# Feed-forward phase: Strassen-type weight sums on the vector engine, done for two ring slots per instruction

A Trainium2 kernel in raw Bass, reviewed for correctness before it was run.

## The reference

~~~python
import jax, jax.numpy as jnp
from jax import lax
import numpy as np
D_MODEL = 2048
BATCH = 1
SEQ = 512
DEPTH = 1
SB_HEADS = 8
SB_HEAD_DIM = 128
SB_WIDTH = SB_HEADS * SB_HEAD_DIM
SB_BLOCK = 128
HG_HEADS = 8
HG_KEY_DIM = 128
HG_VAL_DIM = 128
HG_K_WIDTH = HG_HEADS * HG_KEY_DIM
HG_V_WIDTH = HG_HEADS * HG_VAL_DIM
HG_CHUNK = 64
IN_COLS = 3 * SB_WIDTH + 2 * HG_K_WIDTH + 2 * HG_V_WIDTH + 2 * D_MODEL
D_FF = 5632
CONV_WIDTH = 3
EPS = 1e-6
kernel_name = "hybrid_stickbreaking_hgrn2_convffn"
def rmsnorm(x, g):
    xf = x.astype(jnp.float32)
    y = xf * lax.rsqrt(jnp.mean(xf * xf, axis=-1, keepdims=True) + EPS)
    return (y * g.astype(jnp.float32)).astype(x.dtype)
def split_heads(a, n_heads):
    b, s, w = a.shape
    return a.reshape(b, s, n_heads, w // n_heads).transpose(0, 2, 1, 3)
def merge_heads(a):
    b, h, s, d = a.shape
    return a.transpose(0, 2, 1, 3).reshape(b, s, h * d)
def stick_breaking_attention(q, k, v):
    seq = q.shape[2]
    scale = SB_HEAD_DIM ** -0.5
    outs = []
    for blk in range(seq // SB_BLOCK):
        t0, t1 = blk * SB_BLOCK, (blk + 1) * SB_BLOCK
        qb = q[:, :, t0:t1].astype(jnp.float32)
        kb = k[:, :, :t1].astype(jnp.float32)
        z = jnp.einsum('bhtd,bhsd->bhts', qb, kb) * scale
        t_idx = t0 + jnp.arange(SB_BLOCK)[:, None]
        s_idx = jnp.arange(t1)[None, :]
        strict = s_idx < t_idx
        log_keep = jnp.where(strict, jax.nn.log_sigmoid(-z), 0.0)
        later = lax.cumsum(log_keep, axis=3, reverse=True) - log_keep
        log_w = jnp.where(strict, jax.nn.log_sigmoid(z) + later, -jnp.inf)
        w = jnp.exp(log_w)
        outs.append(jnp.einsum('bhts,bhsd->bhtd', w, v[:, :, :t1].astype(jnp.float32)))
    return jnp.concatenate(outs, axis=2).astype(v.dtype)
def hgrn2_chunkwise(q, k, v, log_f):
    b_, h_, seq, dk = q.shape
    dv = v.shape[-1]
    n_chunks = seq // HG_CHUNK
    def to_chunks(a):
        return jnp.moveaxis(a.astype(jnp.float32).reshape(b_, h_, n_chunks, HG_CHUNK, a.shape[-1]), 2, 0)
    qc, kc, vc, gc = to_chunks(q), to_chunks(k), to_chunks(v), to_chunks(log_f)
    causal = jnp.tril(jnp.ones((HG_CHUNK, HG_CHUNK), dtype=bool))[:, :, None]
    def step(state, inp):
        qi, ki, vi, gi = inp
        b = jnp.cumsum(gi, axis=2)
        o_inter = jnp.einsum('bhtd,bhde->bhte', qi * jnp.exp(b), state)
        diff = b[:, :, :, None, :] - b[:, :, None, :, :]
        decay = jnp.exp(jnp.where(causal, diff, -jnp.inf))
        scores = jnp.einsum('bhtd,bhsd,bhtsd->bhts', qi, ki, decay)
        o_intra = jnp.einsum('bhts,bhse->bhte', scores, vi)
        b_last = b[:, :, -1:, :]
        k_dec = ki * jnp.exp(b_last - b)
        new_state = jnp.exp(b_last[:, :, 0, :])[..., None] * state + jnp.einsum('bhsd,bhse->bhde', k_dec, vi)
        return new_state, o_inter + o_intra
    state0 = jnp.zeros((b_, h_, dk, dv), jnp.float32)
    _, o = lax.scan(step, state0, (qc, kc, vc, gc))
    return jnp.moveaxis(o, 0, 2).reshape(b_, h_, seq, dv)
def causal_depthwise_conv(a, w, bias):
    seq = a.shape[1]
    a_pad = jnp.pad(a, ((0, 0), (CONV_WIDTH - 1, 0), (0, 0)))
    out = bias
    for j in range(CONV_WIDTH):
        out = out + w[j] * a_pad[:, j:j + seq]
    return out
def setup_inputs(seed: int = 0) -> dict:
    key = jax.random.key(seed)
    ks = jax.random.split(key, 16)
    f32 = jnp.float32
    nrm = lambda k, shape, s: jax.random.normal(k, shape, f32) * s
    return {
        "x": nrm(ks[0], (BATCH, SEQ, D_MODEL), 1.0),
        "g_mix": 1.0 + nrm(ks[1], (DEPTH, D_MODEL), 0.02),
        "w_in": nrm(ks[2], (DEPTH, D_MODEL, IN_COLS), D_MODEL ** -0.5),
        "g_q": 1.0 + nrm(ks[3], (DEPTH, SB_HEAD_DIM), 0.02),
        "g_k": 1.0 + nrm(ks[4], (DEPTH, SB_HEAD_DIM), 0.02),
        "lb_logits": nrm(ks[5], (DEPTH + 1, HG_K_WIDTH), 0.5),
        "g_hg_out": 1.0 + nrm(ks[6], (DEPTH, HG_VAL_DIM), 0.02),
        "p_a": nrm(ks[7], (DEPTH, SB_WIDTH, D_MODEL), SB_WIDTH ** -0.5),
        "p_b": nrm(ks[8], (DEPTH, HG_V_WIDTH, D_MODEL), HG_V_WIDTH ** -0.5),
        "w_o": nrm(ks[9], (DEPTH, D_MODEL, D_MODEL), D_MODEL ** -0.5),
        "g_ffn": 1.0 + nrm(ks[10], (DEPTH, D_MODEL), 0.02),
        "w_up": nrm(ks[11], (DEPTH, D_MODEL, 2 * D_FF), D_MODEL ** -0.5),
        "conv_w": nrm(ks[12], (DEPTH, CONV_WIDTH, 2 * D_FF), CONV_WIDTH ** -0.5),
        "conv_b": nrm(ks[13], (DEPTH, 2 * D_FF), 0.02),
        "w_down": nrm(ks[14], (DEPTH, D_FF, D_MODEL), D_FF ** -0.5),
    }
def reference(x, g_mix, w_in, g_q, g_k, lb_logits, g_hg_out, p_a, p_b, w_o,
              g_ffn, w_up, conv_w, conv_b, w_down):
    splits = [SB_WIDTH, 2 * SB_WIDTH, 3 * SB_WIDTH,
              3 * SB_WIDTH + HG_K_WIDTH, 3 * SB_WIDTH + 2 * HG_K_WIDTH,
              3 * SB_WIDTH + 2 * HG_K_WIDTH + HG_V_WIDTH,
              3 * SB_WIDTH + 2 * HG_K_WIDTH + 2 * HG_V_WIDTH,
              3 * SB_WIDTH + 2 * HG_K_WIDTH + 2 * HG_V_WIDTH + D_MODEL]
    lower_bounds = jnp.cumsum(jax.nn.softmax(lb_logits.astype(jnp.float32), axis=0), axis=0)
    h = x
    for layer in range(DEPTH):
        u = rmsnorm(h, g_mix[layer])
        proj = u @ w_in[layer]
        sb_q, sb_k, sb_v, hg_q, hg_f, hg_i, hg_og, gate_a, gate_b = jnp.split(proj, splits, axis=-1)
        q = rmsnorm(split_heads(sb_q, SB_HEADS), g_q[layer])
        k = rmsnorm(split_heads(sb_k, SB_HEADS), g_k[layer])
        v = split_heads(sb_v, SB_HEADS)
        y_a = merge_heads(stick_breaking_attention(q, k, v))
        lb = lower_bounds[layer].reshape(1, HG_HEADS, 1, HG_KEY_DIM)
        f = lb + (1.0 - lb) * jax.nn.sigmoid(split_heads(hg_f, HG_HEADS).astype(jnp.float32))
        o_b = hgrn2_chunkwise(jax.nn.silu(split_heads(hg_q, HG_HEADS)), 1.0 - f,
                              split_heads(hg_i, HG_HEADS), jnp.log(f))
        o_b = rmsnorm(o_b, g_hg_out[layer])
        y_b = (merge_heads(o_b) * jax.nn.silu(hg_og.astype(jnp.float32))).astype(h.dtype)
        m = jax.nn.sigmoid(gate_a) * (y_a @ p_a[layer]) + jax.nn.sigmoid(gate_b) * (y_b @ p_b[layer])
        h = h + m @ w_o[layer]
        up = rmsnorm(h, g_ffn[layer]) @ w_up[layer]
        up = causal_depthwise_conv(up, conv_w[layer], conv_b[layer])
        gate, val = jnp.split(up, 2, axis=-1)
        h = h + (jax.nn.silu(gate) * val) @ w_down[layer]
    return h
_drawn_inputs = setup_inputs
def setup_inputs(seed=0):
    import zlib
    import numpy as np
    out = dict(_drawn_inputs(seed))
    spreads = {}
    factors = {'g_mix': 4.102,
     'g_q': 28.393,
     'g_k': 26.674,
     'lb_logits': 2.908,
     'g_hg_out': 8.0,
     'g_ffn': 13.263,
     'conv_b': 13.085}
    for name, (base, spread) in spreads.items():
        noise = np.random.default_rng([zlib.crc32(name.encode()), seed]).standard_normal(out[name].shape)
        drawn = base * np.exp(spread * noise) if base else spread * noise
        out[name] = __import__('jax').numpy.asarray(drawn.astype(out[name].dtype))
    for name, factor in factors.items():
        out[name] = (out[name] * factor).astype(out[name].dtype)
    return out
~~~

## The kernel before

This version passed the check below.

Parts that the change does not touch are left out, as marked.

~~~python
import numpy as np
import concourse.bass as bass
from concourse import mybir
F32 = mybir.dt.float32
F32R = mybir.dt.float32r
I32 = mybir.dt.int32
ALU = mybir.AluOpType
ACT = mybir.ActivationFunctionType
P = 128
SEQ = 512
DM = 2048
KT = DM // P
HEADS = 8
FF = 5632
FT = FF // P
EPS = 1e-6
SCALE = float(P) ** -0.5
MASKED = -(2.0 ** 100)
UK = 8
UC = UK * P
WSLOTS = 4
LEAD = 2
NB = SEQ // P
SUB = [2, 8, 32]
VC4 = 192
STAGE4 = SEQ + NB * VC4
HEAD_UNITS = 14
HEAD_TILES = 7
HEADS_PER_BODY = 2
# ... lines 30 to 33 left out
GROUP = 4
GATES = 2 * KT
GATE_TILES = 8
GATE_PAIRS = (GATES - GATE_TILES) // 2
PAIR_SLOTS = GATE_PAIRS * (KT // 2)
START_G = UNITS1
START_P = START_G + 2 * GATE_TILES
START2 = START_P + PAIR_SLOTS
RAWS, PLACES = 3, 3
START3 = START2 + UNITS2
START4 = START3 + UNITS3
HALF = SEQ // 2
KP = KT // 2
CYCLE = KP + GROUP
RING = 6
SC = 4 * P
WC = 7 * P
GROUPS_F = [[0, 1]] + [list(range(4 * g + 2, 4 * g + 6)) for g in range(10)] + [[FT - 2, FT - 1]]
STAGES, END_STAGES, END = 2, 8, 168
LAST = 2
XS = [(0, 1), (1, 2), (2, 3), (3, 4)] + [(k, k + 2) for k in range(4, KT, 2)]
WARM, HALVED = 14, 3
# ... lines 56 to 76 left out
TABLE = feed_forward_slots()
SLOTS = len(TABLE)
NPRE, NGATE, BATCH = 24, PAIR_SLOTS // 2, 12
LANES = 3
UPS = [sum(t[0] == "up" for t in TABLE[NPRE:n]) for n in range(SLOTS + 1)]
START_F = [TABLE.index(("up", f, 0)) for f in range(FT)]
assert [t[1] for t in TABLE[:NPRE]] == [f for f in range(3) for _ in range(KP)] and NPRE % RING == 0
assert SLOTS == 528
DOWNS = sorted((d, c) for t in TABLE if t[0] == "down" for c, d, _, _, last in t[1] if last)
assert END == min(part[1] for t in TABLE[START_F[-1] + CYCLE:] for part in t[1])
assert [d for d, c in DOWNS] == list(range((len(GROUPS_F) - 1) * KT + 8))
S4, A12, A22, A11, S1, S3, S2 = range(7)
B21, B22, B11, T1, T3, T2, T4 = range(7)
PRODUCTS = [(A11, B11, 0, 0), (S2, T2, 0, 1), (A12, B21, 1, 0), (S4, B22, 1, 1),
            (A22, T4, 2, 0), (S1, T1, 2, 1), (S3, T3, 3, 0)]
DVE_STEPS4 = 7
TILES_G = HEADS * HEAD_TILES
TILES2 = TILES_G + GATES
TILES3 = TILES2 + 2 * KT
ROW = [0, 512, 896, 1152, 1280]
P_MIX, P_FFN, P_CONV = 0, KT, 2 * KT
P_LB0 = P_CONV + 2 * FT * 4
P_LB1 = P_LB0 + HEADS
P_GQ = P_LB1 + HEADS
P_GK, P_GH = P_GQ + 1, P_GQ + 2
NPAR = P_GQ + 3
EXP_LN_SET, SIGMOID_SET = 6, 2
SUMSQ = [{2: "q", 4: "k", 21: "out"}, {6: "q", 7: "k", 21: "out"}]
T_UNITS = [5, 6, 8, 10, 11, 12, 14]
# ... lines 106 to 113 left out
def build_program(nc, x_t, wstream, wgates, wslots, wfirst, params, out_t):
    gates_dram = nc.dram_tensor("gates_scratch", (KT, 2, P, SEQ), F32, kind="Internal").ap()
    sums_dram = nc.dram_tensor("sums_scratch", (NGATE + NPRE, P, WC), F32, kind="Internal").ap()
    base = (nc.sbuf_base + 63) // 64 * 64
    T = SEQ * 4
# ... lines 119 to 122 left out
    w_hi = [sb(f"w_hi{j}", UC, 8 * UC * j + 4 * UC, F32R) for j in range(WSLOTS)]
    g_raw = [sb(f"g_raw{j}", WC, 4 * WC * j) for j in range(RAWS)]
    g_hi = [sb(f"g_hi{j}", WC, 4 * WC * (RAWS + 2 * j), F32R) for j in range(PLACES)]
    g_lo = [sb(f"g_lo{j}", WC, 4 * WC * (RAWS + 2 * j + 1), F32R) for j in range(PLACES)]
    assert 4 * WC * (RAWS + 2 * PLACES) <= 8 * WSLOTS * UC
    R1 = 12 * WSLOTS * UC
    R2 = R1 + 2 * KT * T
# ... lines 130 to 141 left out
    NZ = ROW[4]
# ... lines 143 to 151 left out
    NP = SEQ + SEQ // 2
    prod, prod_lo = sb("prod", NP, 32 * 1024), sb("prod_lo", NP, 32 * 1024, F32R)
    prod_hi = sb("prod_hi", NP, 32 * 1024 + 4 * NP, F32R)
    S = sb("S", NB * SEQ, at)
    cq = sb("cq", 6 * P, at + NB * T)
    kc = sb("kc", SEQ, at + NB * T + 4 * 6 * P)
    pre = sb("pre", SEQ, at + NB * T + 4 * 6 * P + T)
    suf = sb("suf", SEQ, at + NB * T + 4 * 6 * P + 2 * T)
    assert at + NB * T + 4 * 6 * P + 3 * T <= R4
    tile = [R4 + j * T for j in range(12)]
    qn, kn, v_in, v_tok = (sb(n, SEQ, tile[j]) for j, n in enumerate(("qn", "kn", "v_in", "v_tok")))
    sq, ms, rs, tmp, r_tok, og = (sb(n, SEQ, tile[4 + j]) for j, n in
                                  enumerate(("sq", "ms", "rs", "tmp", "r_tok", "og")))
    TOP = ROW[2]
    S_hi, S_lo = sb("S_hi", TOP, 40 * 1024, F32R), sb("S_lo", TOP, 40 * 1024 + 4 * TOP, F32R)
    v_hi2, v_lo2 = sb("v_hi2", 2 * P, 40 * 1024 + 8 * TOP, F32R), sb("v_lo2", 2 * P, tile[3], F32R)
    assert 8 * TOP + 8 * P <= 8 * 1024
    sq_lo = sb("sq_lo", SEQ, tile[4], F32R)
    sq_hi = sb("sq_hi", SEQ, 32 * 1024 + 8 * NP, F32R)
    t_at = [R3 + j * 4 * T for j in range(4)] + [32 * 1024, 40 * 1024, tile[0], tile[4]]
    t_hi = [sb(f"t_hi{j}", 2 * SEQ, a, F32R) for j, a in enumerate(t_at)]
    u_raw = [sb(f"u_raw{j}", 2 * SEQ, a) for j, a in enumerate(t_at)]
    t_lo = [sb(f"t_lo{j}", 2 * SEQ, a + 2 * T, F32R) for j, a in enumerate(t_at)]
    g_out = [sb(f"g_out{j}", SEQ, tile[10 + j]) for j in range(2)]
    g_in = [sb(f"g_in{j}", 2 * SEQ, tile[2 * j]) for j in range(2)]
    xr = [sb(f"xr{j}", SEQ, tile[j]) for j in range(2)]
    hb = [sb(f"hb{j}", SEQ, tile[10 + j]) for j in range(2)]
    c0 = R4 + 12 * T
    lmask = sb("lmask", 64 + len(SUB) * VC4, c0)
    c1 = c0 + 4 * (64 + len(SUB) * VC4)
    ident = sb("ident", P, c1)
    ntri_r = sb("ntri_r", P, c1 + 4 * P, F32R)
    nones_r = sb("nones_r", P, c1 + 8 * P, F32R)
    mask = sb("mask", P, c1 + 12 * P)
    ones_r = sb("ones_r", P, c1 + 20 * P, F32R)
    c1 += 24 * P
    K = 1024
    ring_at = [0, 7 * K, 14 * K, 21 * K, R1 + 46 * K, R1 + 53 * K]
    w4_raw = [sb(f"w4_raw{j}", WC, a) for j, a in enumerate(ring_at)]
    w4_lo = [sb(f"w4_lo{j}", WC, a, F32R) for j, a in enumerate(ring_at)]
    w4_hi = [sb(f"w4_hi{j}", WC, a + 4 * WC, F32R) for j, a in enumerate(ring_at)]
    VC = 7 * HALF
    kp_at = [R2 + 8 * VC * j for j in range(4)] + [32 * K, R1, R1 + 32 * K, R1 + 14 * K]
    v_hi = [sb(f"v_hi{j}", VC, a, F32R) for j, a in enumerate(kp_at)]
    v_lo = [sb(f"v_lo{j}", VC, a + 4 * VC, F32R) for j, a in enumerate(kp_at)]
    assert 32 * K + 8 * VC + T <= R1 and kp_at[3] + 8 * VC + 4 * T <= R4 and R1 + 64 * K == R2
    vr_at = [R4 - 4 * T, R4 - 2 * T, tile[2]]
    v_raw = [sb(f"v_raw{j}", 2 * SEQ, a) for j, a in enumerate(vr_at)]
    t_raw = sb("t_raw", 4 * HALF, c0)
    gu_sum, gv_sum, gg_sum = sb("gu_sum", HALF, c0), sb("gv_sum", HALF, c0 + T // 2), sb("gg_sum", SEQ, c0 + T)
    assert c0 + 2 * T <= c1
    s_at = [R1 + 28 * K, R1 + 60 * K, R4 - 4 * T, R4 - 2 * T] + [R4 + 2 * T * j for j in range(4)]
    s_hi = [sb(f"s_hi{j}", SEQ, a, F32R) for j, a in enumerate(s_at)]
    s_raw = [sb(f"s_raw{j}", SEQ, a + T) for j, a in enumerate(s_at)]
    s_lo = [sb(f"s_lo{j}", SEQ, a + T, F32R) for j, a in enumerate(s_at)]
    PAD = 2
    a_pad = [sb("a_gate", SEQ + PAD, tile[8]), sb("a_val", SEQ + PAD, tile[8] + T + 32)]
    y_gate, y_val = sb("y_gate", SEQ, tile[10] + 64), sb("y_val", SEQ, tile[11] + 64)
    stage = [sb(f"stage{j}", SEQ, c0 + 64 + T * j) for j in range(STAGES)]
    assert c0 + 64 + STAGES * T <= c1
    stage_end = [sb(f"stage_end{j}", SEQ, R2 + T * j) for j in range(END_STAGES)]
    part_sum = sb("part_sum", LAST * SEQ, R2 + T * END_STAGES)
    last_out = sb("last_out", LAST * SEQ, R2 + T * (END_STAGES + LAST))
    u_sum, v_sum, g_sum = sb("u_sum", HALF, 28 * K), sb("v_sum", HALF, 29 * K), sb("g_sum", SEQ, 30 * K)
    r_tok4 = sb("r_tok4", SEQ, 46 * K)
    c0 = c1
    ones = sb("ones", P, c0)
    c0 += 4 * P
    par = sb("par", NPAR, c0)
    c0 = (c0 + 4 * NPAR + 31) // 32 * 32
    lb = sb("lb", 4 * HEADS, c0)
    c0 += 16 * HEADS
    gq_s = sb("gq_s", 1, c0)
    wait_cell = sb("wait_cell", 1, c0 + 32)
    first_cell = sb("first_cell", 1, c0 + 64)
    c0 += 96
    assert base + c0 <= nc.sbuf_usable_end
    ntri, nones, nmask = (sb(n, P, tile[j]) for j, n in enumerate(("ntri", "nones", "nmask")))
    bank = [nc.alloc_psum_tensor(f"bank{j}", [P, SEQ], F32) for j in range(8)]
    Z = bank[2:6]
# ... lines 232 to 272 left out
    h_sq_ready, v_raw_ready, t_step, t_ready, v_hi_ready, v_ready = (
        sem("h_sq_ready"), sem("v_raw_ready"), sem("t_step"), sem("t_ready"), sem("v_hi_ready"), sem("v_ready"))
    w4_in = [sem(f"w4_in{j}") for j in range(RING)]
    w4_step, w4_sums, w4_hi_ready, w4_ready, slot_done = (
        sem("w4_step"), sem("w4_sums"), sem("w4_hi_ready"), sem("w4_ready"), sem("slot_done"))
    p1_ready, up_out, first_out, a_ready, dve4_step = (
        sem("p1_ready"), sem("up_out"), sem("first_out"), sem("a_ready"), sem("dve4_step"))
# ... lines 280 to 288 left out
    def cols(t, j, n=SEQ):
        return t[:, bass.ds(j * n, n)] if not isinstance(j, int) else t[:, j * n:(j + 1) * n]
    def col(t, j):
        return t[:, bass.ds(j, 1)] if not isinstance(j, int) else t[:, j:j + 1]
    def place(n):
        return n, n % RING, n // RING + 1
    def entry(n):
        return TABLE[n]
    def summed(n):
        return n < NPRE
    def is_up(n):
        return entry(n)[0] == "up"
    def exists(n):
        return n < SLOTS
    def stage_of(d):
# ... lines 304 to 316 left out
    def halves(t, m, c=SEQ):
        return t[:, 0:c].rearrange("p (g two r) -> p g two r", two=2, r=m)
    KINDS = [(1, 0, 96), (2, 96, 64), (3, 160, 32)]
    ROUND = [(0, 1), (2,)]
# ... lines 321 to 332 left out
    def gate_unit(k):
        return WSLOTS + START_P + KP * (k + 1)
    def blocks(t, j, n=1):
        return t[:, j * P:(j + n) * P]
    def part(t, j, n=1):
        return t[:, j * HALF:(j + n) * HALF]
    with nc.Block() as block:
        @block.sync
        def _(sp_):
            def load_unit(n, slot):
                sp_.dma_start(w_raw[slot][:, :], wstream[n, :, :]
                              if isinstance(n, int) else wstream[bass.ds(n, 1), :, :]
                              .rearrange("o p c -> (o p) c")).then_inc(w_in_slot[slot], 16)
            def load_slot(n, ring):
                sp_.dma_start(w4_raw[ring][:, 0:SC], wslots[n, :, :]
                              if isinstance(n, int) else wslots[bass.ds(n, 1), :, :]
                              .rearrange("o p c -> (o p) c")).then_inc(w4_in[ring], 16)
            HC = UC // 2
            def load_half(n, half):
# ... lines 352 to 398 left out
            for n in range(NPRE):
                if n < RING:
                    sp_.wait_ge(unit_done, WSLOTS + START4 - WSLOTS + min(n, WSLOTS - 1) + 1)
                else:
                    sp_.wait_ge(slot_done, n - RING + 1)
                sp_.dma_start(w4_raw[n % RING][:, :], sums_dram[NGATE + n, :, :]).then_inc(w4_in[n % RING], 16)
            with sp_.Fori(NPRE // RING, SLOTS // RING) as r:
                for ring in range(RING):
                    sp_.wait_ge(slot_done, r * RING + (ring + 1 - RING))
                    load_slot(r * RING + ring, ring)
            _, c = DOWNS[-LAST]
            d = max(d for d, c_ in DOWNS[:-LAST] if c_ >= c)
            for e in range(d + 1 - STAGES, d + 1):
                _, done, value = stage_of(e)
                sp_.wait_ge(done, value)
            sp_.wait_ge(slot_done, SLOTS - RING)
            sp_.dma_start(part_sum[:, :], out_t[:, c * SEQ:]).then_inc(part_sum_in, 16)
            sp_.wait_ge(last_ready, 1)
# ... lines 417 to 424 left out
        def _(pool):
# ... lines 426 to 452 left out
            def first_sums(stage_, batch):
# ... lines 454 to 456 left out
                for n in range(batch * BATCH, (batch + 1) * BATCH):
# ... lines 458 to 464 left out
                    if stage_ == 1:
                        pool.dma_start(at_(S1, 2), at_(A22, 2), accum_op=ALU.add).then_inc(done, 16)
                    if stage_ == 2:
                        pool.dma_start(at_(S2), at_(S1), accum_op=ALU.add).then_inc(done, 16)
                    if stage_ == 3:
                        pool.dma_start(at_(S4), at_(S2), accum_op=ALU.add).then_inc(done, 16)
            batches = (NGATE + NPRE) // BATCH
            for turn in range(batches + 3):
# ... lines 473 to 526 left out
        def _(act):
# ... lines 528 to 545 left out
            HC = UC // 2
# ... lines 547 to 551 left out
            XC = KT * SEQ // 4
# ... lines 553 to 593 left out
            def head_steps(i, hh, p):
# ... lines 595 to 632 left out
                if p == 7 + 3 * late:
# ... lines 634 to 636 left out
                    act.activation(later_hi[:, :], later[:, :], ACT.Copy).then_inc(later_hi_ready, 1)
                if p == 8 and not late:
                    values(1)
                if p == 9 + 3 * late:
# ... lines 641 to 681 left out
            def phase1_body(i):
                for hh in range(HEADS_PER_BODY):
                    for p in range(HEAD_UNITS):
                        split_ahead(0, i, BODY1, hh * HEAD_UNITS + p)
                        if not i == hh == 0:
                            head_steps(i, hh - 1, HEAD_UNITS + p)
                        head_steps(i, hh, p)
# ... lines 689 to 705 left out
            YC = GROUP * SEQ
# ... lines 707 to 730 left out
                    gate_hi(j + 2)
                else:
                    if j + 2 == PAIR_SLOTS:
                        act.wait_ge(w_ready, START2)
                    split_ahead(START_P, 0, 0, j)
                if j == 3:
                    high_sums(KP - 1)
                if j > PAIR_SLOTS - KP and j % 2 == 1:
                    y_high((j - (PAIR_SLOTS - KP)) // 2)
            gate_p1(GATE_PAIRS - 1)
            load_tables(SIGMOID_SET)
            with act.Fori(0, KT // 2) as i:
                for c in range(2):
                    for p in range(2):
                        split_ahead(START2, i, 2 * 2, 2 * c + p)
                        if p == 0:
                            act.wait_ge(gate_in[c], i * 16 + 16)
                            act.activation(g_in[c][:, :], g_in[c][:, :], ACT.Sigmoid).then_inc(gate_sig, 1)
                        if p == 1:
                            act.wait_ge(m_raw_ready, i * 2 + (c + 1))
                            act.activation(cols(m_hi, i * 2 + c), cols(m_raw, i * 2 + c),
                                           ACT.Copy).then_inc(m_hi_ready, 1)
            def tile3(c):
                i = c // 2
                act.wait_ge(tile_out, 2 + TILES3 + c + 1)
                if c % 2 == 0 and i >= 3:
                    act.wait_ge(v_ready, i - 2)
                at_ = SEQ * (1 - c % 2)
                act.activation(v_raw[i % 3][:, at_:at_ + SEQ], hb[c % 2][:, :], ACT.Copy,
                               scale=col(par, P_FFN + c)).then_inc(v_raw_ready, 1)
                act.activation(sq[:, :], hb[c % 2][:, :], ACT.Square).then_inc(h_sq_ready, 1)
            def hi_kp(i):
                act.wait_ge(t_ready, i + 1)
                act.activation(v_hi[i][:, 0:3 * HALF], v_raw[i % 3][:, 0:3 * HALF], ACT.Copy)
                act.activation(v_hi[i][:, 3 * HALF:VC], t_raw[:, :], ACT.Copy).then_inc(v_hi_ready, 1)
            def hi_slot(n):
                if exists(n):
                    at_, ring, loads = place(n)
                    if is_up(n) and not summed(n):
                        act.wait_ge(w4_sums, UPS[n] + 1)
                    else:
                        act.wait_ge(w4_in[ring], loads * 16)
                    width = WC if is_up(n) else SC
                    act.activation(w4_hi[ring][:, 0:width], w4_raw[ring][:, 0:width], ACT.Copy).then_inc(w4_hi_ready, 1)
            for i in range(KP - 1):
                for p in range(4):
                    split_ahead(START3, i, 4, p)
                    if p == 0 and 0 < i < 6:
                        hi_kp(i - 1)
                    if p % 2 == 1:
                        tile3(2 * i + p // 2)
            split_ahead(START3, KP - 1, 4, 0)
            split_ahead(START3, KP - 1, 4, 1)
            act.wait_ge(unit_done, WSLOTS + START4 - 2)
            hi_kp(5)
            hi_slot(0)
            hi_kp(6)
            hi_slot(1)
            tile3(KT - 2)
            hi_slot(2)
            def p1_copy(n, f):
                act.wait_ge(slot_done, place(n)[0] - n_since(n, f))
                if f > 1:
                    act.wait_ge(first_out, 1)
                    act.wait_ge(up_out, (f - 1))
                elif f > 0:
                    act.wait_ge(up_out, 1)
                b0 = 4 * (f == 1)
                act.activation(g_sum[:, 0:HALF], bank[b0][:, 0:HALF], ACT.Copy).then_inc(p1_ready, 1)
            def n_since(n, f):
                return n - (START_F[f] + KP)
            def conv_term(n, f, which):
                fn = f
                act.wait_ge(a_ready, fn * 2 + (which + 1))
                if f > 0:
                    act.wait_ge(s_raw_ready, fn)
                at_ = fn * 4 + (P_CONV + 4 * FT * which)
                act.activation((y_gate, y_val)[which][:, :], a_pad[which][:, PAD:PAD + SEQ], ACT.Identity,
                               scale=col(par, at_ + 2), bias=col(par, at_ + 3)).then_inc(conv_start, 1)
# ... lines 810 to 893 left out
        def _(dve):
# ... lines 895 to 908 left out
            XC = KT * SEQ // 4
            HC = UC // 2
# ... lines 911 to 985 left out
            def neighbours():
                X = halves(xl[:, 2 * STAGE4:2 * STAGE4 + SEQ], 1)
                F_, G_, Q, K = (halves(t, 1) for t in (pre, suf, qn, kn))
# ... lines 989 to 995 left out
            def decay(t, m, side, by, at_):
                t_, by_ = halves(t, m), halves(by, m)
                steps.did(dve.tensor_tensor(t_[:, :, side, :], t_[:, :, side, :],
                                            by_[:, :, at_, m - 1:m].broadcast_to((P, SEQ // (2 * m), m)), ALU.mult))
            def stage4(s):
                m = SUB[s]
                g = P // (4 * m)
                at_ = s * STAGE4
                V = xl[:, at_ + SEQ:at_ + STAGE4].rearrange("p (b c) -> p b c", b=NB)
                one, two, three_ = (V[:, :, o:o + w].rearrange("p b (g i r) -> p b g i r", g=g, r=m)
                                    for _, o, w in KINDS)
                F_, Q = (t[:, :].rearrange("p (b g f) -> p b g f", b=NB, g=g) for t in (pre, qn))
                def full(j):
                    return F_[:, :, :, (j + 1) * m - 1:(j + 1) * m].broadcast_to((P, NB, g, m))
                steps.did(dve.tensor_tensor(xl[:, at_:at_ + SEQ], kn[:, :], suf[:, :], ALU.mult))
                steps.did(dve.tensor_tensor(V[:, :, 0:96].rearrange("p b (g f) -> p b g f", g=g),
                                            Q[:, :, :, m:4 * m], F_[:, :, :, m:4 * m], ALU.mult))
                steps.wait()
                steps.did(dve.tensor_tensor(two[:, :, :, 1, :], one[:, :, :, 2, :], full(2), ALU.mult))
                steps.did(dve.tensor_tensor(two[:, :, :, 0, :], one[:, :, :, 1, :], full(1), ALU.mult))
                steps.wait(1)
                steps.did(dve.tensor_tensor(three_[:, :, :, 0, :], two[:, :, :, 1, :], full(1), ALU.mult))
                decay(suf, m, 0, pre, 1)
                steps.wait()
# ... lines 1020 to 1025 left out
            def select(rnd):
# ... lines 1027 to 1034 left out
                for s in ROUND[rnd]:
                    g = P // (4 * SUB[s])
                    for half in range(2):
                        for t, o, w in KINDS:
                            bk = stage_bank(s, 2 * half)[:, 0:2 * VC4].rearrange("p (b c) -> p b c", b=2)
                            put(sub_columns(s, t, half),
                                stage_mask(s, t).rearrange("p (g f) -> p g f", g=g).bitcast(I32)
                                .unsqueeze(1).broadcast_to((P, 2, g, w // g)),
                                bk[:, :, o:o + w].rearrange("p b (g f) -> p b g f", g=g),
                                rnd == 1 and half == 1 and t == KINDS[-1][0])
                if rnd == 0:
                    put(diagonal(1), lmask[:, 0:64].rearrange("p (j r) -> p j r", r=1).bitcast(I32)
                        .unsqueeze(1).broadcast_to((P, NB, 64, 1)),
                        misc_b[:, 0:256].rearrange("p (b j r) -> p b j r", b=NB, r=1), True)
            def select_diagonal():
                dve.copy_predicated(diagonal(0), ident[:, :].bitcast(I32).unsqueeze(1).broadcast_to((P, NB, P)),
                                    misc_a[:, :].rearrange("p (b t) -> p b t", b=NB)).then_inc(diagonal_taken, 1)
            def head_steps(i, hh, p):
# ... lines 1053 to 1086 left out
                if p == (5 if late else 1):
# ... lines 1088 to 1091 left out
                    if late:
                        take(2, v_in[:, :])
                if p == 3 and not late:
                    take(1, kn[:, :])
                    squares_lo("k")
# ... lines 1097 to 1106 left out
                if p == (8 if late else 5):
                    normed("k", kn[:, :], col(par, P_GK)).then_inc(qk_ready, 1)
                    if not late:
                        take(2, v_in[:, :])
                if p == 6 + 3 * late:
# ... lines 1112 to 1116 left out
                if p == 7 + 3 * late:
                    if not late:
                        take(3, pre[:, :])
                    dve.wait_ge(log1p_ready, per(1, 1))
# ... lines 1121 to 1206 left out
            def phase1_body(i):
                for hh in range(HEADS_PER_BODY):
                    for p in range(HEAD_UNITS):
                        split_ahead(0, i, BODY1, hh * HEAD_UNITS + p)
                        if not i == hh == 0:
                            head_steps(i, hh - 1, HEAD_UNITS + p)
                        head_steps(i, hh, p)
# ... lines 1214 to 1243 left out
            def gate_sums(j):
                w, u = g_raw[j % RAWS], j // 2
                dve.wait_ge(g_raw_in[j % RAWS], 16 * (j // RAWS + 1))
                dve.tensor_tensor(blocks(w, S1, 2).rearrange("p (a c) -> p a c", a=2),
                                  blocks(w, 0).unsqueeze(1).broadcast_to((P, 2, P)),
                                  blocks(w, A22, 2).rearrange("p (a c) -> p a c", a=2),
                                  ALU.add).then_inc(gw_step, 1)
                dve.wait_ge(gw_step, u * 2 + 1)
                dve.tensor_tensor(blocks(w, S2), blocks(w, S1), blocks(w, A11), ALU.add).then_inc(gw_step, 1)
                dve.wait_ge(gw_step, u * 2 + 2)
                dve.tensor_tensor(blocks(w, S4), blocks(w, A12), blocks(w, S2), ALU.add).then_inc(gw_sums, 1)
            def gate_lo(j):
                dve.wait_ge(w_hi_ready, START_P + j + 1)
                dve.tensor_tensor(g_lo[j % PLACES][:, :], g_raw[j % RAWS][:, :],
                                  g_hi[j % PLACES][:, :].bitcast(F32), ALU.subtract).then_inc(w_ready, 1)
            def gate_pair(k, q):
# ... lines 1260 to 1270 left out
                if q == 1:
                    dve.wait_ge(gate_stored[1], stores)
                    dve.wait_ge(gate_step, done + 2)
                    dve.tensor_tensor(g_out[1][:, :].rearrange("p (a c) -> p a c", a=2),
                                      gv_sum[:, :].unsqueeze(1).broadcast_to((P, 2, HALF)),
                                      bank[b0 + 2][:, :].rearrange("p (a c) -> p a c", a=2), ALU.add).then_inc(gate_step, 1)
                if q == 2:
# ... lines 1278 to 1284 left out
            YC = GROUP * SEQ
# ... lines 1286 to 1348 left out
                            dve.wait_ge(m_hi_ready, i * 2 + (c + 1))
                            dve.wait_ge(m_raw_ready, i * 2 + (c + 1))
                            dve.tensor_tensor(cols(m_lo, i * 2 + c), mr, cols(m_hi, i * 2 + c).bitcast(F32),
                                              ALU.subtract).then_inc(m_ready, 1)
            two_branches(0)
            with dve.Fori(1, KT // 2) as i:
                two_branches(i)
            steps.did(dve.memset(og[:, :], 0.0))
            steps.wait()
            acc0 = steps.n
            def tile3(c):
                j, i = c % 2, c // 2
                done = START3 + 2 * c + 2 if i < KP - 1 else START4 - 1 + j
                dve.wait_ge(xr_in[j], 16 * i + 16)
                if i > 0:
                    dve.wait_ge(h_stored[j], 16 * i)
                dve.wait_ge(unit_done, WSLOTS + done)
                dve.tensor_tensor(hb[j][:, :], bank[BANKS3[j]][:, :], xr[j][:, :], ALU.add).then_inc(tile_out, 1)
                dve.wait_ge(h_sq_ready, c + 1)
                steps.wait()
                steps.did(dve.tensor_tensor(og[:, :], og[:, :], sq[:, :], ALU.add))
            def t_sums(i):
                v = v_raw[i % 3]
                dve.wait_ge(v_raw_ready, 2 * i + 2)
                if i > 0:
                    dve.wait_ge(v_ready, i)
                dve.tensor_tensor(part(t_raw, 0), part(v, 3), part(v, 2), ALU.subtract).then_inc(t_step, 1)
                dve.tensor_tensor(part(t_raw, 1), part(v, 1), part(v, 3), ALU.subtract)
                dve.wait_ge(t_step, 2 * i + 1)
                dve.tensor_tensor(part(t_raw, 2), part(v, 1), part(t_raw, 0), ALU.subtract).then_inc(t_step, 1)
                dve.wait_ge(t_step, 2 * i + 2)
                dve.tensor_tensor(part(t_raw, 3), part(v, 0), part(t_raw, 2), ALU.subtract).then_inc(t_ready, 1)
            def lo_kp(i):
                dve.wait_ge(v_hi_ready, i + 1)
                dve.tensor_tensor(part(v_lo[i], 0, 3), part(v_raw[i % 3], 0, 3), part(v_hi[i], 0, 3).bitcast(F32),
                                  ALU.subtract)
                dve.tensor_tensor(part(v_lo[i], 3, 4), t_raw[:, :], part(v_hi[i], 3, 4).bitcast(F32),
                                  ALU.subtract).then_inc(v_ready, 1)
            def sums(n):
                if not exists(n) or not is_up(n) or summed(n):
                    return
                at_, ring, loads = place(n)
                u = UPS[n]
                w = w4_raw[ring]
                dve.wait_ge(w4_in[ring], loads * 16)
                dve.tensor_tensor(blocks(w, S1, 2).rearrange("p (a c) -> p a c", a=2),
                                  blocks(w, 0).unsqueeze(1).broadcast_to((P, 2, P)),
                                  blocks(w, A22, 2).rearrange("p (a c) -> p a c", a=2),
                                  ALU.add).then_inc(w4_step, 1)
                dve.wait_ge(w4_step, u * 2 + 1)
                dve.tensor_tensor(blocks(w, S2), blocks(w, S1), blocks(w, A11), ALU.add).then_inc(w4_step, 1)
                dve.wait_ge(w4_step, u * 2 + 2)
                dve.tensor_tensor(blocks(w, S4), blocks(w, A12), blocks(w, S2), ALU.add).then_inc(w4_sums, 1)
            def lo_slot(n):
                if exists(n):
                    at_, ring, loads = place(n)
                    width = WC if is_up(n) else SC
                    dve.wait_ge(w4_hi_ready, at_ + 1)
                    dve.tensor_tensor(w4_lo[ring][:, 0:width], w4_raw[ring][:, 0:width],
                                      w4_hi[ring][:, 0:width].bitcast(F32), ALU.subtract).then_inc(w4_ready, 1)
            for i in range(KP - 1):
                for p in range(4):
                    split_ahead(START3, i, 4, p)
                    if p % 2 == 1:
                        tile3(2 * i + p // 2)
                    if p == 1 and 0 < i < 6:
                        lo_kp(i - 1)
                    if p == 3 and i < 6:
                        t_sums(i)
            split_ahead(START3, KP - 1, 4, 0)
            split_ahead(START3, KP - 1, 4, 1)
            sums(0)
            lo_kp(5)
            t_sums(6)
            sums(1)
            lo_slot(0)
            lo_kp(6)
            tile3(KT - 2)
            sums(2)
            lo_slot(1)
            def combine(n, f):
                fn = f
                b0 = 4 * (f == 1)
                dve.wait_ge(p1_ready, fn + 1)
                dve.tensor_tensor(u_sum[:, :], bank[b0][:, HALF:SEQ], g_sum[:, 0:HALF],
                                  ALU.subtract).then_inc(dve4_step, 1)
                dve.wait_ge(dve4_step, fn * DVE_STEPS4 + 1)
                dve.tensor_tensor(v_sum[:, :], u_sum[:, :], bank[b0 + 3][:, 0:HALF],
                                  ALU.subtract).then_inc(dve4_step, 1)
                dve.scalar_tensor_tensor(out=g_sum[:, HALF:SEQ], in0=bank[b0 + 2][:, HALF:SEQ], scalar=-1.0,
                                         in1=u_sum[:, :], op0=ALU.mult, op1=ALU.subtract).then_inc(dve4_step, 1)
            def take_up(n, f):
# ... lines 1441 to 1443 left out
                dve.tensor_tensor(a_pad[1][:, PAD:PAD + SEQ].rearrange("p (a c) -> p a c", a=2),
                                  v_sum[:, :].unsqueeze(1).broadcast_to((P, 2, HALF)),
                                  bank[b0 + 2][:, :].rearrange("p (a c) -> p a c", a=2), ALU.add).then_inc(dve4_step, 1)
                dve.wait_ge(dve4_step, fn * DVE_STEPS4 + 3)
# ... lines 1448 to 1580 left out
        def _(pe):
# ... lines 1582 to 1588 left out
            def unit(n, slot, b, hi, lo, k0, first, last, ready=None, step=None, middle=None):
                pe.wait_ge(w_ready, n + 1)
                for kk in range(UK):
                    if middle is not None and kk == UK // 2:
                        middle()
                    if ready is not None and kk % step == 0:
                        pe.wait_ge(ready, (k0 + kk) // step + 1)
                    ins = three(bank[b][:, :], slot, kk, cols(hi, k0 + kk), cols(lo, k0 + kk),
# ... lines 1597 to 1653 left out
            def head_steps(i, hh, p):
# ... lines 1655 to 1657 left out
                def nth(which):
                    if which == "out":
                        return per(3, 3 if i == HEADS // HEADS_PER_BODY else 5)
                    return per(3, int(which == "k")) + late
                if p in SUMSQ[late] and not (late and p < HEAD_UNITS):
                    if p == 2:
                        pe.wait_ge(diagonal_taken, per(1, 0))
# ... lines 1665 to 1725 left out
            MIDDLE = {5: sum_x, 7: lambda: first_squares(0), 8: lambda: first_squares(1)}
            def phase1_body(i):
                for hh in range(HEADS_PER_BODY):
                    late = i == hh == 0
                    for p in range(HEAD_UNITS):
                        t, half = divmod(p, 2)
                        if half == 0 and not (late and t in (2, 3)):
                            pe.wait_ge(tile_out, i * (HEADS_PER_BODY * HEAD_TILES) + (hh * HEAD_TILES + t + 1))
                        if late and p == 0:
# ... lines 1735 to 1739 left out
                        elif late and p == 3:
                            unit(3, 3, 1, u_hi, u_lo, UK, False, True)
                        elif not (late and p == 1):
                            unit(i * BODY1 + (hh * HEAD_UNITS + p), (hh * HEAD_UNITS + p) % WSLOTS,
                                 t if late and t < 4 else (hh * HEAD_TILES + t) % 2,
                                 u_hi, u_lo, UK * half, half == 0, half == 1,
                                 middle=MIDDLE.get(p) if late else None)
                        if not late:
                            head_steps(i, hh - 1, HEAD_UNITS + p)
                        head_steps(i, hh, p)
# ... lines 1750 to 1758 left out
            def gate_slot(j):
# ... lines 1760 to 1771 left out
                for w, x, b, half in PRODUCTS:
                    out = bank[b0 + b][:, half * HALF:(half + 1) * HALF]
                    wh, wl = (blocks(t[j % PLACES], w) for t in (g_hi, g_lo))
                    if x >= T1:
                        xh, xl_ = part(t_hi[kp], x - T1), part(t_lo[kp], x - T1)
# ... lines 1777 to 1802 left out
            def up_slot(n):
                _, f, kp = entry(n)
                at_, ring, loads = place(n)
                if f == 0:
                    pe.wait_ge(v_ready, kp + 1)
# ... lines 1808 to 1812 left out
                for w, x, b, half in PRODUCTS:
                    out = bank[4 * (f == 1) + b][:, half * HALF:(half + 1) * HALF]
                    wh, wl = (t[ring][:, w * P:(w + 1) * P] for t in (w4_hi, w4_lo))
                    xh, xl_ = (t[kp][:, x * HALF:(x + 1) * HALF] for t in (v_hi, v_lo))
                    nc.tensor.matmul(out, wh, xh, start=kp == 0 and half == 0, stop=False, skip_group_check=True)
                    nc.tensor.matmul(out, wh, xl_, start=False, stop=False, skip_group_check=True)
                    ins = nc.tensor.matmul(out, wl, xh, start=False, stop=kp == KP - 1, skip_group_check=True)
                ins.then_inc(slot_done, 1)
            def in_halves(ring, at_, fs, first):
                for half in range(2):
                    here = slice(HALF * half, HALF * (half + 1))
# ... lines 1824 to 1869 left out
def weight_stream(w_in, p_a, p_b, w_o):
    s = np.empty((START4 - PAIR_SLOTS, P, UC), np.float32)
    wi = column_tiles(w_in)
    H = HEADS
# ... lines 1874 to 1908 left out
def kernel(x, g_mix, w_in, g_q, g_k, lb_logits, g_hg_out, p_a, p_b, w_o, g_ffn, w_up, conv_w, conv_b, w_down):
# ... lines 1910 to 1929 left out
    args = [nc.dram_tensor(n, a.shape, F32, kind="ExternalInput").ap() for n, a in arrays.items()]
    out = nc.dram_tensor("out_t", (P, KT * SEQ), F32, kind="ExternalOutput").ap()
# ... lines 1932 to 1935 left out
~~~

## The change

The up-projection slots need four derived weight blocks, S1/S3, S2 and S4, before they are split into high and low parts. The old code formed them with three vector instructions per slot. The new code forms them for two neighbouring ring slots at once, through a view `w4_two` that spans both slots with a slot dimension. This halves the instruction count and the step waits, and `w4_step` and `w4_sums` now count pairs.

~~~diff
--- before.py
+++ after.py
@@ -187,8 +187,9 @@
     c1 += 24 * P
     K = 1024
     ring_at = [0, 7 * K, 14 * K, 21 * K, R1 + 46 * K, R1 + 53 * K]
     w4_raw = [sb(f"w4_raw{j}", WC, a) for j, a in enumerate(ring_at)]
+    w4_two = [sb(f"w4_two{j}", 4 * WC, ring_at[2 * j]) for j in range(RING // 2)]
     w4_lo = [sb(f"w4_lo{j}", WC, a, F32R) for j, a in enumerate(ring_at)]
     w4_hi = [sb(f"w4_hi{j}", WC, a + 4 * WC, F32R) for j, a in enumerate(ring_at)]
     VC = 7 * HALF
     kp_at = [R2 + 8 * VC * j for j in range(4)] + [32 * K, R1, R1 + 32 * K, R1 + 14 * K]
@@ -766,9 +767,9 @@
             def hi_slot(n):
                 if exists(n):
                     at_, ring, loads = place(n)
                     if is_up(n) and not summed(n):
-                        act.wait_ge(w4_sums, UPS[n] + 1)
+                        act.wait_ge(w4_sums, UPS[n] // 2 + 1)
                     else:
                         act.wait_ge(w4_in[ring], loads * 16)
                     width = WC if is_up(n) else SC
                     act.activation(w4_hi[ring][:, 0:width], w4_raw[ring][:, 0:width], ACT.Copy).then_inc(w4_hi_ready, 1)
@@ -1384,22 +1385,25 @@
                                   ALU.subtract)
                 dve.tensor_tensor(part(v_lo[i], 3, 4), t_raw[:, :], part(v_hi[i], 3, 4).bitcast(F32),
                                   ALU.subtract).then_inc(v_ready, 1)
             def sums(n):
-                if not exists(n) or not is_up(n) or summed(n):
+                if not exists(n) or not is_up(n) or summed(n) or n % 2:
                     return
                 at_, ring, loads = place(n)
-                u = UPS[n]
-                w = w4_raw[ring]
-                dve.wait_ge(w4_in[ring], loads * 16)
-                dve.tensor_tensor(blocks(w, S1, 2).rearrange("p (a c) -> p a c", a=2),
-                                  blocks(w, 0).unsqueeze(1).broadcast_to((P, 2, P)),
-                                  blocks(w, A22, 2).rearrange("p (a c) -> p a c", a=2),
-                                  ALU.add).then_inc(w4_step, 1)
+                u = UPS[n] // 2
+                w = w4_two[ring // 2][:, :].rearrange("p (s c) -> p s c", s=2)
+                def two(j):
+                    return w[:, :, j * P:(j + 1) * P]
+                def two_by_two(j):
+                    return w[:, :, j * P:(j + 2) * P].rearrange("p s (a c) -> p s a c", a=2)
+                for k in range(2):
+                    dve.wait_ge(w4_in[ring + k], loads * 16)
+                dve.tensor_tensor(two_by_two(S1), two(0).unsqueeze(2).broadcast_to((P, 2, 2, P)),
+                                  two_by_two(A22), ALU.add).then_inc(w4_step, 1)
                 dve.wait_ge(w4_step, u * 2 + 1)
-                dve.tensor_tensor(blocks(w, S2), blocks(w, S1), blocks(w, A11), ALU.add).then_inc(w4_step, 1)
+                dve.tensor_tensor(two(S2), two(S1), two(A11), ALU.add).then_inc(w4_step, 1)
                 dve.wait_ge(w4_step, u * 2 + 2)
-                dve.tensor_tensor(blocks(w, S4), blocks(w, A12), blocks(w, S2), ALU.add).then_inc(w4_sums, 1)
+                dve.tensor_tensor(two(S4), two(A12), two(S2), ALU.add).then_inc(w4_sums, 1)
             def lo_slot(n):
                 if exists(n):
                     at_, ring, loads = place(n)
                     width = WC if is_up(n) else SC
~~~

## The check

The check is the build for the chip, then a run in the instruction-level simulator with its race detector on. The run must end, and the outputs must be finite and agree with the reference within bounds. The ways it can end:

A. it passes
B. a data race: two accesses to the same memory (SBUF, PSUM or DRAM) that nothing orders, a PSUM bank conflict among them
C. a semaphore race: a wait that different increments can meet, or an increment or clear that is not ordered with a wait and can change what the wait sees
D. deadlock or hang: instructions wait on each other for ever, whether the build finds the cycle, the simulator stops, or the run times out
E. NaN or inf turns up in an output or on the way
F. wrong values: finite, but they differ from the reference by more than the check allows
G. a read of memory that was never written or still holds another tile's data, or an access out of bounds
H. the build refuses the kernel: no space, an operand or instruction that the hardware rules do not allow, or a check of the builder such as low-precision accumulation
I. the chip stops the program with an error

## The review, before the run

**Layout of the pair view.** `WC` is 896 floats, so raw/lo takes 3584 bytes and hi the next 3584. One slot is therefore 7168 bytes, exactly `7 * K`. `ring_at` puts slots 0/1, 2/3 and 4/5 exactly 7K apart, and the pair 4/5 at `R1 + 46 * K` and `R1 + 53 * K` is included. `w4_two` has `4 * WC` columns. With `s=2` the stride is 1792 floats, so `two(j)` hits block j of both raw areas and never touches hi.

**Operand shapes.** `two(0).unsqueeze(2).broadcast_to((P, 2, 2, P))` matches `two_by_two(S1)` = S1,S3 and `two_by_two(A22)` = A22,A11, the same algebra as before. Three free dimensions on `tensor_tensor` already occur in `stage4`, for example `two[:, :, :, 1, :]` with a broadcast `full(2)`. All operands start at partition 0. Numerics are unchanged.

**Pairing.** Each up tile has `KP` = 8 slots. `p1_copy` waits for `START_F[f] + KP` finished slots, so the eight are consecutive.
- `NPRE` = 24, and the cycle is 8 + 4 = 12 slots.
- The totals fit 32 leading up slots, forty cycles of 12 and 16 closing down slots: 32 + 480 + 16 = 528.
- Every `START_F` is then even. An even up slot n has n+1 in the same tile, and n, n+1 lie in rings (0,1), (2,3) or (4,5).
- `loads = n // RING + 1` is the same for both. The table builder is not shown, so the evenness is inferred.

**Counts.** `UPS[n]` is even for the first slot of a pair, so `u = UPS[n] // 2` numbers pairs from 0. Each pair adds two to `w4_step`, and the waits `u * 2 + 1` and `u * 2 + 2` fit. Each pair adds one to `w4_sums`. `hi_slot` waits for `UPS[n] // 2 + 1`, the same value for both members. No other reader of these semaphores is visible.

**Ordering.**
- S2 reads S1 after the first `w4_step` wait. S4 overwrites block 0 after the second.
- Both loads are awaited by `dve.wait_ge(w4_in[ring + k], loads * 16)`. Each load follows `slot_done` for the ring's former tenant, so PE reads of the old lo and hi are over.
- ACT reads raw only after `w4_sums`.
- `lo_slot` overwrites raw only after `w4_hi_ready`.
- Even a detector that takes the whole span of the pair, hi included, finds only ordered accesses. The next load waits for `slot_done` again, so the `w4_in` waits are not ambiguous.

**Uninitialised reads.** Down slots use width `SC`. Up slots have S1, S3 and S2 of both slots written before the copy at width `WC`. The first 24 slots arrive with sums already stored and return early.

**Deadlock, the least trusted place.** `sums(m)` now needs load m+1, hence slot m-5 finished, where before it needed slot m-6.
- The prologue runs `sums(2)` and then `lo_slot(1)`. If the main loop keeps that lead, `lo_slot(m-2)` precedes `sums(m)`, so slot m-5 already has its operands.
- With m even, m-6 and m-5 form one aligned pair. They are two ups of one tile or two downs, so no new tile start and no new evacuation of banks 0 to 3 enters.
- For m = START+2 and START+4 the new requirement is the second and fourth down slot of the previous cycle. Their banks need the evacuation of older outputs. For one-column down slots over four banks, that means the down slot four earlier.
- This closes if evacuation lags its slot by no more than about three steps. Those loop lines are hidden.
- SP's load loop waits only on `slot_done`, so it adds no cycle.

A: 80%, B: 4%, C: 2%, D: 8%, E: 1%, F: 2%, G: 1%, H: 2%, I: 0%.

Forecast: A

## The result

The version read memory that it had not written, or went out of bounds.

~~~text
RuntimeError: Attempt to read data for sbuf tensor w4_two1_157 (id: 114) accessed memory that's potentially conflicting with
  - w4_raw2_152 (line 120, 
~~~

## The repair

A later version passed the same check. Against the failing version:

~~~diff
--- before.py
+++ after.py
@@ -181,20 +181,20 @@
     c1 = c0 + 4 * (64 + len(SUB) * VC4)
     ident = sb("ident", P, c1)
     ntri_r = sb("ntri_r", P, c1 + 4 * P, F32R)
     nones_r = sb("nones_r", P, c1 + 8 * P, F32R)
     mask = sb("mask", P, c1 + 12 * P)
     ones_r = sb("ones_r", P, c1 + 20 * P, F32R)
     c1 += 24 * P
     K = 1024
     ring_at = [0, 7 * K, 14 * K, 21 * K, R1 + 46 * K, R1 + 53 * K]
-    w4_raw = [sb(f"w4_raw{j}", WC, a) for j, a in enumerate(ring_at)]
     w4_two = [sb(f"w4_two{j}", 4 * WC, ring_at[2 * j]) for j in range(RING // 2)]
+    w4_raw = [w4_two[j // 2][:, 2 * WC * (j % 2):2 * WC * (j % 2) + WC] for j in range(RING)]
     w4_lo = [sb(f"w4_lo{j}", WC, a, F32R) for j, a in enumerate(ring_at)]
     w4_hi = [sb(f"w4_hi{j}", WC, a + 4 * WC, F32R) for j, a in enumerate(ring_at)]
     VC = 7 * HALF
     kp_at = [R2 + 8 * VC * j for j in range(4)] + [32 * K, R1, R1 + 32 * K, R1 + 14 * K]
     v_hi = [sb(f"v_hi{j}", VC, a, F32R) for j, a in enumerate(kp_at)]
     v_lo = [sb(f"v_lo{j}", VC, a + 4 * VC, F32R) for j, a in enumerate(kp_at)]
     assert 32 * K + 8 * VC + T <= R1 and kp_at[3] + 8 * VC + 4 * T <= R4 and R1 + 64 * K == R2
     vr_at = [R4 - 4 * T, R4 - 2 * T, tile[2]]
     v_raw = [sb(f"v_raw{j}", 2 * SEQ, a) for j, a in enumerate(vr_at)]
~~~

## Why

**The fault.** The change declares another tensor over bytes that `w4_raw` already covers. `w4_raw` stays as `[sb(f"w4_raw{j}", WC, a) for j, a in enumerate(ring_at)]`. The new `w4_two` is another set of `sb(...)` tensors starting at `ring_at[2 * j]`. `w4_two1` starts at `ring_at[2]`, which is also the start of `w4_raw2`.

**Order of events.**
1. The sync engine loads a slot with `sp_.dma_start(w4_raw[ring][:, 0:SC], ...)`. `SC` is four blocks, so blocks 0 to 3 of that ring place are written under the name `w4_raw`.
2. `sums(n)` waits for both loads, and the data is there.
3. Its first `tensor_tensor` reads `two(0)` and `two_by_two(A22)`, which are blocks 0, 2 and 3 of both places, under the name `w4_two`.

The simulator refuses a read of bytes that still belong to another tensor, and the message names exactly that pair: a read for `w4_two1_157`, conflicting with `w4_raw2_152`. No `w4_two` access had claimed those bytes since the load, which was their last writer. The addresses are right and the waits are in place. What fails is that the writer and the reader use different tensors.

The opposite direction would probably be refused next: `hi_slot` reads `w4_raw[ring][:, 0:width]`, in which S1, S3, S2 and S4 were written through `w4_two`. The run stopped before any evidence of that.

**The repair.** The two declarations act together. `w4_two` is declared first, and `w4_raw` becomes `w4_two[j // 2][:, 2 * WC * (j % 2):2 * WC * (j % 2) + WC]`. For odd j the offset is 2 × 896 floats, or 7168 bytes, exactly the `7 * K` between the two places. Every `w4_raw` access keeps its address, but it is now a slice of the tensor that `sums` reads. The load, the sums, the ACT copy and the raw operand of `lo_slot` therefore share one tensor.

No instruction, address, wait or count changes, and the later version passed. The repair corrects the declaration of memory that was already addressed correctly; it moves no data differently. `w4_lo` and `w4_hi` remain separate tensors over the same region. In the visible lines each is written under its own name before it is read under it, and that arrangement passed before and after.

**What is not settled.** The message is cut off, so further conflicting tensors may have followed. The trip is not given. `w4_two1` means ring 2, so n is even with `n % RING` equal to 2. The table builder is left out, so the exact slot cannot be counted. The message fits a table in which the first unsummed up slot lies at ring 2. Were slot 24 an up slot, `w4_two0` would be expected first.

## On a chip

Probably no harm on a chip; the checker alone objects. The SBUF page of the Trainium skill says that an operand is a start address with step and count pairs, and the code gives both tensors the same addresses with the loads awaited, so the instruction would read the right bytes. Nothing was run on a chip.

## The review in hindsight

The review proved the layout: "`two(j)` hits block j of both raw areas". It then treated equal addresses as the same memory for every check. Under "Uninitialised reads" it asked only whether the blocks had been written, not under which tensor. It even imagined "a detector that takes the whole span of the pair", but tested it only for ordering.

Two lines set side by side would have shown the fault: `load_slot` writes `w4_raw[ring][:, 0:SC]`, while `sums` reads `w = w4_two[ring // 2][:, :]`, and the two come from separate `sb(...)` calls. Where the older code shows both the write and the read of this ring, the bytes are read under the name that last wrote them, and the float32 view of a high part goes through `.bitcast(F32)` on the same tensor. The new view broke that habit. G got 1%.

The 8% for deadlock went to lines that proved harmless. The inferred table of "32 leading up slots" also sits badly with a message naming `w4_two1`, since slot 24 would then have been an up slot at ring 0.

## What to carry to other kernels

When a change adds a wider or reshaped view of existing memory, check that it is a slice of the tensor through which the data is written, not a new tensor allocated at the same address. For each read, name the tensor that last wrote those bytes; correct addresses and waits do not satisfy a simulator that tracks which tensor owns them. Declare the widest tensor once and derive the narrower views of the same data from it by slicing.
